# A change to a kernel

A Trainium2 kernel in Tile. Each change is traced through the code before it is run; then its result is given, and at the end why.

## The inputs

From the reference program:

~~~python
D_MODEL = 1024
BATCH = 1
SEQ = 1024
DEPTH = 2
CTX_LEN = 256
GRID_W = 64
D_MIX = D_MODEL
NORM_EPS = 1e-6
A_WIDTH = D_MIX // 4
A_GROUPS = 4
A_CHUNK = 128
A_LN_EPS = 1e-5
B_HEADS = 4
B_HEAD_DIM = D_MIX // 16
B_WIDTH = B_HEADS * 2 * B_HEAD_DIM
B_QBLOCK = 128
ROPE_THETA = 10000.0
C_HEADS = 4
C_HEAD_DIM = D_MIX // 16
C_WIDTH = C_HEADS * C_HEAD_DIM
C_CONV = 5
C_CHUNK = 64
IN_SPLITS = [A_WIDTH] * 3 + [B_WIDTH] * 4 + [C_WIDTH] * 4 + [C_HEADS] * 4
D_IN = sum(IN_SPLITS)
IN_OFFSETS = [int(o) for o in np.cumsum(IN_SPLITS)[:-1]]
kernel_name = 'hybrid_gmlp_diffattn_gdn_prefix_block'
_drawn_inputs = setup_inputs
def setup_inputs(seed: int = 0) -> dict:
    key = jax.random.key(seed)
    ks = jax.random.split(key, 20)
    f32 = jnp.float32
    nrm = lambda k, s: jax.random.normal(k, s, dtype=f32)
    dt = jnp.exp(jax.random.uniform(ks[17], (DEPTH, 2, C_HEADS), dtype=f32,
                                    minval=math.log(1e-3), maxval=math.log(1e-1)))
    return {
        'x': nrm(ks[0], (BATCH, SEQ, D_MODEL)),
        'c': nrm(ks[1], (BATCH, D_MODEL)),
        'ctx': nrm(ks[2], (BATCH, CTX_LEN, D_MODEL)),
        'c_ctx': nrm(ks[3], (D_MODEL,)),
        'w_ada': nrm(ks[4], (DEPTH, D_MODEL, 3 * D_MODEL)) * (0.5 * D_MODEL ** -0.5),
        'b_ada': nrm(ks[5], (DEPTH, 3 * D_MODEL)) * 0.02,
        'norm_w': 1.0 + 0.02 * nrm(ks[6], (DEPTH, D_MODEL)),
        'w_in': nrm(ks[7], (DEPTH, D_MODEL, D_IN)) * D_MODEL ** -0.5,
        'w_out': nrm(ks[8], (DEPTH, D_MIX, D_MODEL)) * D_MIX ** -0.5,
        'a_ln_w': 1.0 + 0.02 * nrm(ks[9], (DEPTH, A_WIDTH)),
        'a_ws': nrm(ks[10], (DEPTH, A_GROUPS, A_CHUNK, A_CHUNK)) * A_CHUNK ** -0.5,
        'a_bs': 1.0 + 0.02 * nrm(ks[11], (DEPTH, A_GROUPS, A_CHUNK)),
        'b_lam': nrm(ks[12], (DEPTH, 4, B_HEAD_DIM)) * 0.1,
        'b_subln_w': 1.0 + 0.02 * nrm(ks[13], (DEPTH, 2 * B_HEAD_DIM)),
        'c_conv_w': nrm(ks[14], (DEPTH, C_CONV, 3 * C_WIDTH)) * C_CONV ** -0.5,
        'c_a_log': jnp.log(jax.random.uniform(ks[15], (DEPTH, 2, C_HEADS), dtype=f32, minval=1.0, maxval=16.0)),
        'c_dt_bias': dt + jnp.log(-jnp.expm1(-dt)),
        'c_norm_w': 1.0 + 0.02 * nrm(ks[16], (DEPTH, C_HEAD_DIM)),
        'final_norm_w': 1.0 + 0.02 * nrm(ks[18], (D_MODEL,)),
    }
def setup_inputs(seed=0):
    import zlib
    import numpy as np
    out = dict(_drawn_inputs(seed))
    spreads = {}
    factors = {'ctx': 2.696,
     'norm_w': 6.181,
     'a_ln_w': 8.0,
     'a_bs': 8.0,
     'b_lam': 8.0,
     'b_subln_w': 64.0,
     'c_a_log': 3.483,
     'c_norm_w': 64.0,
     'final_norm_w': 8.364,
     'c_dt_bias': 2.696}
    for name, (base, spread) in spreads.items():
        noise = np.random.default_rng([zlib.crc32(name.encode()), seed]).standard_normal(out[name].shape)
        drawn = base * np.exp(spread * noise) if base else spread * noise
        out[name] = __import__('jax').numpy.asarray(drawn.astype(out[name].dtype))
    for name, factor in factors.items():
        out[name] = (out[name] * factor).astype(out[name].dtype)
    return out
~~~

## The kernel

This version passes the check below. Parts that the changes do not touch are left out, as marked.

~~~python
import math
import numpy as np
import concourse.bass as bass
import concourse.tile as tile
from concourse import mybir
F32 = mybir.dt.float32
F32R = mybir.dt.float32r
AF = mybir.ActivationFunctionType
ALU = mybir.AluOpType
AX = mybir.AxisListType
PSUM = bass.MemoryType.PSUM
DRAM = bass.MemoryType.DRAM
P = 128
DM = 1024
KC = 8
NCTX = 256
NTOK = 1280
NT = 10
EPS = 1e-6
LAYERS = 2
NAW = 14
CU, CV, CZ = 0, 256, 512
BQ, BK, BV, BZ = 768, 1280, 1792, 2304
GQ, GK, GV, GZ = 2816, 3072, 3328, 3584
def shape_constants():
    ident = np.eye(128, dtype=np.float32)
    i = np.arange(128)
    same = (i[:, None] // 64) == (i[None, :] // 64)
# ... lines 29 to 41 left out
    cos = np.tile(np.cos(ang).astype(np.float32), (4, 1))
    sin = np.tile((np.sin(ang) * sign[:, None]).astype(np.float32), (4, 1))
    return {"masks": np.ascontiguousarray(masks), "cossin": np.ascontiguousarray(np.stack([cos, sin], axis=1))}
def build(tc, A, out, dbg=None, stop=None):
    nc = tc.nc
    V, S, G, T = nc.vector, nc.scalar, nc.gpsimd, nc.tensor
    from contextlib import ExitStack
    es = ExitStack()
    const = es.enter_context(tc.tile_pool(name="const", bufs=1))
    big = es.enter_context(tc.tile_pool(name="big", bufs=1))
    dram = es.enter_context(tc.tile_pool(name="dram", bufs=1, space=DRAM))
    def dma(o, i):
        nc.sync.dma_start(out=o, in_=i)
    def dmar(o, i):
        nc.gpsimd.dma_start(out=o, in_=i)
    def dr(name, shape, dt=F32):
        return dram.tile(shape, dt, name=name)
    def slot(shape, dt=F32, name="s"):
        return big.tile(shape, dt, tag="S", bufs=8, name=name, padded_shape=None)
    def wslot(shape, dt=F32, name="w"):
        return big.tile(shape, dt, tag="W", bufs=8, name=name)
    def t2(shape, dt=F32, name="t2"):
        return big.tile(shape, dt, tag="T2", bufs=5, name=name)
    def sm(shape, name="sm"):
        return big.tile(shape, F32, tag="sm", bufs=14, name=name)
    def smg(shape, name="smg"):
        return big.tile(shape, F32, tag="smg", bufs=8, name=name)
    def bc(ap, n, axis):
        shp = list(ap.shape)
        shp.insert(axis, n)
        return ap.unsqueeze(axis).to_broadcast(shp)
    ident = const.tile([P, 128], F32, name="ident")
    dma(ident, A["masks"][:, 0:128])
    mhalf = const.tile([P, 17], F32, name="mhalf")
    G.memset(mhalf[:, 0:16], -0.5)
    G.memset(mhalf[:, 16:17], -1.0)
    def pair(t, st, key, load=None):
        if t % 2 == 0:
            st[key] = t2([P, 2, 256], name=key)
            if load is not None:
                dma(st[key], load[t:t + 2].rearrange("t p c -> p t c"))
        return st[key][:, t % 2]
    def put(t, st, key, dst):
        if t % 2:
            dma(dst[t - 1:t + 1].rearrange("t p c -> p t c"), st[key])
    def rsq(o, i):
        n = i.shape[-1]
        G.tensor_tensor(out=o, in0=i, in1=mhalf[:, 0:n], op=ALU.pow)
    def affine(o, i, a, b):
        V.tensor_scalar(out=o, in0=i, scalar1=float(a), scalar2=float(b), op0=ALU.mult, op1=ALU.add)
    cact = const.tile([P, KC, 2], F32, name="cact")
    cf = const.tile([P, 16], F32, name="cf")
    ones = const.tile([P, 1], F32, name="ones")
    G.memset(ones, 1.0)
    W = Ws = [None, None]
    def cond_consts(ps):
        rows = t2([16, 128], name="crow")
        dma(rows[0:8], A["c"].rearrange("o (k p) -> (o k) p", p=P))
        dma(rows[8:16], A["c_ctx"].rearrange("(k p) -> k p", p=P))
        pt = ps.tile([P, 512], F32, tag="g", name="ptc0")
        T.transpose(pt[:, 0:16], rows, ident[0:16, 0:16])
        th = cf
        S.activation(out=th, in_=pt[:, 0:16], func=AF.Tanh, scale=0.5)
        V.scalar_tensor_tensor(out=th, in0=th, scalar=1.0, in1=pt[:, 0:16], op0=ALU.add, op1=ALU.mult)
        V.tensor_scalar(out=th, in0=th, scalar1=0.5, scalar2=None, op0=ALU.mult)
        V.tensor_copy(cact.rearrange("p k w -> p w k"), th.rearrange("p (w k) -> p w k", w=2))
    def layer_consts(l, ps):
        W = {}
# ... lines 110 to 114 left out
        pt = ps.tile([P, 512], F32, tag="g", name="ptrow")
        T.transpose(pt[:, 0:66], rows, ident[0:66, 0:66])
        cols = const.tile([P, 66], F32, name=f"cols{l}")
# ... lines 118 to 121 left out
        W["sc"] = const.tile([P, KC, 2], F32, name=f"sc{l}")
        W["sh"] = const.tile([P, KC, 2], F32, name=f"sh{l}")
        W["gate"] = dr(f"gate{l}", [2, DM])
        W["bs"] = const.tile([P, 4], F32, name=f"bs{l}")
        V.tensor_scalar(out=W["bs"], in0=cols[:, 62:66], scalar1=0.5, scalar2=None, op0=ALU.mult)
        return W
    def layer_consts2(l, W, ps, gp):
        lw = gp.tile([P, 256], F32, tag="lnw", bufs=1, name=f"lnw{l}")
        dma(lw, A["a_ln_w"][l].partition_broadcast(P))
        W["lnw"] = lw
        sw = gp.tile([P, 128], F32, tag="subw", bufs=1, name=f"subw{l}")
# ... lines 133 to 137 left out
        cw = gp.tile([P, 64], F32, tag="cnw", bufs=1, name=f"cnw{l}")
# ... lines 139 to 141 left out
        dtb = gp.tile([P, 8], F32, tag="dtb", bufs=1, name=f"dtb{l}")
        dma(dtb, A["c_dt_bias"][l].rearrange("d h -> (d h)").partition_broadcast(P))
        W["dtb"] = dtb
        al = gp.tile([P, 8], F32, tag="alog", bufs=1, name=f"alog{l}")
        dma(al, A["c_a_log"][l].rearrange("d h -> (d h)").partition_broadcast(P))
        S.activation(out=al, in_=al, func=AF.Exp)
# ... lines 148 to 156 left out
        S.activation(out=e2, in_=e2, func=AF.Exp)
        nl = const.tile([P, 1], F32, tag="nlam", name=f"nlam{l}")
# ... lines 159 to 161 left out
    def layer_ws(l, W, ps, gp):
        ws = t2([P, 4, 128], name="wsraw")
        dma(ws, A["a_ws"][l].rearrange("g i j -> i g j"))
        pt = ps.tile([P, 512], F32, tag="g", name="ptws")
        for g in range(4):
            T.transpose(pt[:, g * 128:(g + 1) * 128], ws[:, g, :], ident)
        W["wsT"] = gp.tile([P, 4, 128], F32, tag="wsT", bufs=1, name=f"wsT{l}")
        S.activation(out=W["wsT"].rearrange("p g i -> p (g i)"), in_=pt, func=AF.Copy, scale=0.5)
    def ada_gen(l, ps, alloc, parts, depth):
        steps = [(part, k) for part in parts for k in range(KC)]
        raws = []
        def load():
            if len(raws) < len(steps):
                part, k = steps[len(raws)]
                raw = alloc(F32, "aw")
                dma(raw, A["w_ada"][l][k * 128:(k + 1) * 128, part * 1024:(part + 1) * 1024])
                raws.append(raw)
# ... lines 179 to 181 left out
        pt = None
        for i, (part, k) in enumerate(steps):
            if k == 0:
                pr = ps.tile([P, 512], F32, tag="g", name="pada")
# ... lines 186 to 189 left out
            if k == KC - 1:
                a = alloc(F32, "arow", [2, 1024])
                if part < 2 and pt is None:
                    pt = ps.tile([P, 512], F32, tag="g", name="padT")
# ... lines 194 to 209 left out
    def ada_mod(W, pt):
        pv = pt[:, 0:32].rearrange("p (c w) -> p c w", w=2)
        bA = W["bada"]
        V.tensor_tensor(out=W["sh"], in0=pv[:, 0:8, :], in1=bc(bA[:, 0:8], 2, 2), op=ALU.add)
        V.tensor_tensor(out=W["sc"], in0=pv[:, 8:16, :], in1=bc(bA[:, 8:16], 2, 2), op=ALU.add)
        V.scalar_tensor_tensor(out=W["sc"], in0=W["sc"], scalar=1.0, in1=bc(W["nw"], 2, 2), op0=ALU.add, op1=ALU.mult)
    def gate_slow(l, ps):
        ws = (0, 1) if l == 0 else (0,)
        steps = [(h, k) for h in range(2) for k in range(KC)]
        raws = []
        def load():
            if len(raws) < len(steps):
                h, k = steps[len(raws)]
                raw = t2([P, 512], name="aw2")
                dma(raw, A["w_ada"][l][k * 128:(k + 1) * 128, 2048 + h * 512:2560 + h * 512])
                raws.append(raw)
        load()
        yield
        for n, (h, k) in enumerate(steps):
# ... lines 229 to 238 left out
            if k == KC - 1:
                for w, a in zip(ws, acc):
                    p = ps.tile([P, 512], F32, tag="g", name="pgs")
# ... lines 242 to 261 left out
    def h_group(hT, W, g, xn, ps):
        which = 1 if g == 0 else 0
        for kk in range(4):
            pt = ps.tile([P, 2, 256], F32, tag="g", name="pth")
# ... lines 266 to 270 left out
            for k2 in range(2):
                k = kk * 2 + k2
                if g == 0 and k2:
                    V.tensor_scalar(out=h32[:, k2, :], in0=pt[:, k2, :], scalar1=W["sc"][:, k, which:which + 1],
                                    scalar2=W["sh"][:, k, which:which + 1], op0=ALU.mult, op1=ALU.add)
# ... lines 276 to 280 left out
                E = V if k2 else G
                E.tensor_tensor(out=hT[k][:, 1, g * 256:(g + 1) * 256], in0=h32[:, k2, :], in1=hi.bitcast(F32),
                                op=ALU.subtract)
    def wblock(wd, c0, n, perm=False, alloc=wslot, eng=None):
        his, los = [], []
        for hf in range(2):
            raw = alloc([P, 4, n], name="wraw")
            dma(raw, wd[hf * 512:(hf + 1) * 512, c0:c0 + n].rearrange("(k p) c -> p k c", p=P))
            hi = wslot([P, 4, n], F32R, name="whi")
            lo = wslot([P, 4, n], F32R, name="wlo")
            if perm:
                src = raw.rearrange("p k (c s a x) -> p a (k c) s x", s=2, a=2, x=32)
                hv = hi.rearrange("p k (c a s x) -> p a (k c) s x", s=2, a=2, x=32)
                lv = lo.rearrange("p k (c a s x) -> p a (k c) s x", s=2, a=2, x=32)
                for a in range(2):
                    S.copy(hv[:, a], src[:, a])
                    (V if hf else G).tensor_tensor(out=lv[:, a], in0=src[:, a], in1=hv[:, a].bitcast(F32), op=ALU.subtract)
            else:
                S.copy(hi, raw)
                (eng or (G, V)[hf]).tensor_tensor(out=lo, in0=raw, in1=hi.bitcast(F32), op=ALU.subtract)
            his.append(hi)
            los.append(lo)
        return his, los
    def wk(ws, k):
        return ws[k // 4][:, k % 4]
    def col_block(hT, blk, groups, consume, psm, tick=None):
        his, los = blk
        for ct in range(2):
            for t0, n in groups:
                ps = psm.tile([P, 512], F32, tag="mm", name="pscol")
# ... lines 311 to 318 left out
    def tok_block(hT, blk, tiles, n, consume, psm, c0=0, tick=None):
        his, los = blk
        todo = []
        for t in tiles:
            a, b = c0(t) if callable(c0) else (0, n)
            ps = psm.tile([P, 512], F32, tag="mm", name="pstok")
            i = 0
            for wsrc, hl in ((his, 0), (his, 1), (los, 0)):
                for k in range(KC):
                    T.matmul(ps[:, a:b], hT[k][:, hl, t * 128:(t + 1) * 128], wk(wsrc, k)[:, a:b],
                             start=(i == 0), stop=(i == 23))
                    i += 1
            todo.append(consume(t, ps))
            if len(todo) > 2 and todo[-3]:
                todo[-3]()
            if tick:
                tick(1)
        for f in todo[-2:]:
            if f:
                f()
    def gz_setup(l, W, gx):
        tiles = list(range(2, NT)) if l == LAYERS - 1 else list(range(NT))
        gt = gx.tile([P, NT, 16], F32, tag="gates", bufs=1, name="gates")
        def zc_consume(t, ps):
            V.tensor_copy(gt[:, t, :], ps[:, 256:272])
            if t in tiles:
                th = t2([P, 256], name="zth")
                S.activation(out=th, in_=ps[:, 0:256], func=AF.Tanh, scale=0.5)
                V.scalar_tensor_tensor(out=th, in0=th, scalar=1.0, in1=ps[:, 0:256], op0=ALU.add, op1=ALU.mult)
                zv = th.rearrange("p (h d) -> p h d", h=4)
                G.tensor_tensor(out=zv, in0=zv, in1=bc(W["cnw"], 4, 1), op=ALU.mult)
                dma(D[l]["zC"][t], th)
        def run(hT, blk, ts, psm):
            tok_block(hT, blk, ts, 272, zc_consume, psm, c0=lambda t: (0, 272) if t in tiles else (256, 272))
        return gt, run
    def layer(l, W, hT, ps_m, gp, ps_g, D, blk, gt, hook):
        last = l == LAYERS - 1
        G2, G1 = 9, 7
        tiles = list(range(2, NT)) if last else list(range(NT))
        wd = A["w_in"][l]
        tiles0 = range(NT)
        groups = [(0, 512), (512, 512), (1024, 256)]
        groups_q = [(256, 512), (768, 512)] if last else groups
        gs = ExitStack()
        gx, gp = gp, gs.enter_context(tc.tile_pool(name=f"gg{l}", bufs=1, side="right"))
        g2 = ExitStack()
        gk = g2.enter_context(tc.tile_pool(name=f"gk{l}", bufs=1, side="right"))
        masks = gk.tile([P, 384], F32, tag="masks", bufs=1, name="masks")
        dma(masks, A["masks"][:, 128:512])
        cossin = gx.tile([P, 2, 64], F32, tag="cossin", bufs=1, name="cossin")
# ... lines 369 to 371 left out
        mraw = gk.tile([P, 512], F32, tag="g2", bufs=G2, name="mraw")
        dma(mraw[:, 0:384], A["masks"][:, 512:896])
        mr = gk.tile([P, 384], F32R, tag="mr", bufs=1, name="mr")
# ... lines 375 to 377 left out
        beta = gp.tile([P, 2, NT, 4], F32, tag="beta", bufs=1, name="beta")
        S.activation(out=beta.rearrange("p d t h -> p t d h"), in_=gt[:, :, 0:8].rearrange("p t (d h) -> p t d h", d=2),
                     func=AF.Exp, scale=-1.0)
        V.tensor_scalar(out=beta, in0=beta, scalar1=1.0, scalar2=None, op0=ALU.add)
        V.reciprocal(beta, beta)
        nd = gp.tile([P, 3, 32, 32], F32, tag="nd", bufs=1, name="nd")
        nc1 = gp.tile([P, 8, 32], F32, tag="nc1", bufs=1, name="nc1")
        n12 = gp.tile([P, NT, 4, 32], F32, tag="n12", bufs=1, name="n12")
        G.memset(nd[:, 2, 16:32, :], 0.0)
        half = gp.tile([P, 2], F32, tag="half", bufs=1, name="half")
        V.tensor_reduce(out=half, in_=ident.rearrange("p (c b x) -> p b c x", c=2, b=2), axis=AX.XY, op=ALU.add)
        def sml(name):
            return gk.tile([P, NT, 8], F32, tag="g1", bufs=G1, name=name)
# ... lines 391 to 395 left out
        S.activation(out=e8, in_=ab, func=AF.Exp, scale=-1.0)
# ... lines 397 to 412 left out
        ghr = gk.tile([P, NT, 8], F32R, tag="g8h", bufs=1, name="g8h")
        S.copy(ghr, g8)
        gh = ghr.bitcast(F32)
        gl = gk.tile([P, NT, 8], F32, tag="g8l", bufs=1, name="g8l")
        V.tensor_tensor(out=gl, in0=g8, in1=gh, op=ALU.subtract)
        pe = ps_g.tile([P, 512], F32, tag="g", name="pcum")
# ... lines 419 to 421 left out
        EG = gp.tile([P, 4, NT, 4], F32, tag="EG", bufs=1, name="EG")
        S.activation(out=EG.rearrange("p a t h -> p (a t h)"), in_=pe[:, 0:160], func=AF.Exp)
        EGL = gp.tile([P, 2, NT, 4], F32, tag="EGL", bufs=1, name="EGL")
        LX = 1288
        NJ = 1284
        conv_state = {}
        def conv_finish(ci, X):
            acc = gk.tile([P, NJ], F32, tag="g5", bufs=3, name="cacc")
# ... lines 430 to 436 left out
            for t0, nt, j0 in ((0, 2, 0), (2, 4, 260), (6, 4, 260 + 512))[lo // 260:]:
                pt = ps_g.tile([P, 4, 128], F32, tag="g", name="ptc")
                for i in range(nt):
                    T.transpose(pt[:, i, :], acc[:, j0 + i * 128:j0 + (i + 1) * 128], ident)
                o = gk.tile([P, 4, 128], F32, tag="g2", bufs=G2, name="cout")
# ... lines 442 to 456 left out
        def conv_consume(base):
            def f(ct, t0, n, ps):
                if t0 in (0, 256):
                    X = gk.tile([P, LX], F32, tag="g5", bufs=3, name="convx")
# ... lines 461 to 467 left out
                else:
                    X = conv_state["X"]
# ... lines 470 to 480 left out
        def prep0(t):
            qk = gk.tile([P, 512], F32, tag="g2", bufs=G2, name="qk")
            e0 = 0 if t in tiles else 4
            dma(qk[:, e0 * 64:], D["gk"][t, :, e0 * 64:512])
            return qk, e0
        def prep1(t, qk, e0):
            pt = ps_g.tile([P, 512], F32, tag="g", name="ptqk")
# ... lines 488 to 491 left out
            qkT = gk.tile([P, 512], F32, tag="g2", bufs=G2, name="qkT")
            S.copy(qkT[:, e0 * 64:], pt[:, e0 * 64:])
            Es = []
            for d, (mk, tri, lastc) in enumerate(dirs):
                gms = []
                for eng, gv in ((G, gh), (V, gl)):
                    gm = gk.tile([P, 4, 64], F32R, tag="g1", bufs=G1, name="gm")
                    eng.tensor_tensor(out=gm, in0=bc(tri, 4, 1), in1=bc(gv[:, t, d * 4:d * 4 + 4], 64, 2), op=ALU.mult)
                    gms.append(gm.rearrange("p h i -> p (h i)"))
                pd = ps_g.tile([P, 512], F32, tag="g", name="pd")
# ... lines 502 to 504 left out
                E = gk.tile([P, 512], F32, tag="g2", bufs=G2, name="E")
# ... lines 506 to 509 left out
        def prep2(t, qkT, Es):
            pk = ps_g.tile([P, 2, 256], F32, tag="g", name="pkq")
# ... lines 512 to 518 left out
            for d, (mk, tri, lastc) in enumerate(dirs):
                E = Es[d]
                Nt = gk.tile([P, 256], F32, tag="g1", bufs=G1, name="Nt")
# ... lines 522 to 534 left out
                AQ = gk.tile([P, 2, 256], F32, tag="g2", bufs=G2, name="AQ")
# ... lines 536 to 540 left out
        def solve():
            pf = ExitStack()
            gf = pf.enter_context(tc.tile_pool(name=f"gf{l}", bufs=1, side="right"))
            F = gf.tile([P, 3, 32, 32], F32, name="F")
# ... lines 545 to 547 left out
            bt = gf.tile([P, 4, 32], F32, name="bt")
            bp = gf.tile([P, 2, 32], F32, name="bp")
# ... lines 550 to 563 left out
            for k in range(31, 0, -1):
                n = 32 - k
                tv = gf.tile([P, 3, 256], F32, tag="tmp", bufs=2, name="stmp")[:, :, 0:k * n].rearrange("p s (r c) -> p s r c", r=k)
# ... lines 567 to 576 left out
        def pre(d, t, u):
# ... lines 578 to 581 left out
            WY = u["WY"] = gp.tile([P, 2, 4, 64], F32, tag="wy", bufs=4, name="WY")
# ... lines 583 to 586 left out
            QT = gp.tile([P, 128], F32, tag="qt", bufs=3, name="QT")
            kv = gp.tile([P, 2, 4, 64], F32, tag="g2", bufs=7, name="kv")
# ... lines 589 to 592 left out
            if t in tiles:
                AQ = u["AQ"] = gp.tile([P, 2, 256], F32, tag="g2", bufs=7, name="AQr")
                dma(AQ.rearrange("p c x -> p (c x)"), D["AQ"][d, t])
            yield
            pl = ps_g.tile([P, 512], F32, tag="g", name="pl2")
# ... lines 598 to 607 left out
            pl2 = ps_g.tile([P, 512], F32, tag="g", name="pl3")
# ... lines 609 to 619 left out
            ke = gp.tile([P, 4, 64], F32, tag="g1", bufs=G1, name="ke")
# ... lines 621 to 623 left out
            pw = ps_g.tile([P, 512], F32, tag="g", name="pw")
# ... lines 625 to 631 left out
        def scan(ts, us):
# ... lines 633 to 639 left out
            for d in halves:
                if second[d]:
                    o2[d] = gp.tile([P, 256], F32, tag="g1", bufs=G1, name="otb")
                    dma(o2[d], D["oF"][ts[d]])
                    zt[d] = gp.tile([P, 256], F32, tag="g1", bufs=G1, name="zt")
                    dma(zt[d], D["zC"][ts[d]])
            ot = [gp.tile([P, 256], F32, tag="fin", bufs=2, name="ot") for d in halves] if live else None
            def each(ps, lhs, rhs):
                for h in range(4):
                    for d in halves:
                        T.matmul(ps[R[d], h * 64:h * 64 + 64], lhs(d, h), rhs(d)[:, h * 64:h * 64 + 64], start=True, stop=True)
            for n in range(2):
                R, O = (side(n), side(1 - n)), (side(1 - n), side(n))
                VS, Sd = [None, None], [None, None]
                for d in halves:
                    if "VS" not in prevs[d]:
                        VS[d] = gp.tile([P, 256], F32, tag=f"vs{d}", bufs=2, name="VS")
# ... lines 657 to 660 left out
                    Sd[d] = gp.tile([P, 4, 64], F32, tag="sd", bufs=2, name="Sd")
# ... lines 662 to 664 left out
                pA = ps_g.tile([P, 512], F32, tag="g", name="pA")
# ... lines 666 to 669 left out
                pS = ps_g.tile([P, 512], F32, tag="g", name="pS")
                each(pS, lambda d, h: us[d]["kt"][R[d], h, :], lambda d: VS[d][R[d]])
                for d in halves:
                    VN = gp.tile([P, 256], F32, tag=f"vs{d}", bufs=2, name="VS")
                    V.tensor_tensor(out=VN[R[d]], in0=Sd[d][R[d]].rearrange("p h x -> p (h x)"), in1=pS[R[d], 0:256], op=ALU.add)
                    prevs[d]["VS"] = VN
                if live:
                    po = ps_g.tile([P, 512], F32, tag="g", name="po")
# ... lines 678 to 699 left out
        def run(*gens):
            for g in gens:
                if g is not None:
                    next(g, None)
        qks = [prep0(0), prep0(1)]
        ps1 = prep1(0, *qks[0])
# ... lines 706 to 712 left out
        gm = gs.enter_context(tc.tile_pool(name=f"gm{l}", bufs=1, side="right"))
        M = gm.tile([P, 3, 32, 32], F32, name="M")
        solve()
        gp = gs.enter_context(tc.tile_pool(name=f"gn{l}", bufs=1, side="right"))
# ... lines 717 to 738 left out
        def av_consume(t, ps):
# ... lines 740 to 751 left out
            def later():
                p2 = ps_m.tile([P, 512], F32, tag="mm", name="psA")
                vg = vn.rearrange("p (t g d) -> p t g d", t=2, g=4)
                for g in range(4):
                    T.matmul(p2[:, g * 128:(g + 1) * 128].rearrange("p (t d) -> p t d", t=2), W["wsT"][:, g, :], vg[:, :, g, :],
                             start=True, stop=True)
                V.tensor_tensor(out=vg, in0=p2.rearrange("p (g t d) -> p t g d", t=2, g=4),
                                in1=bc(W["lnw"].rearrange("p (g d) -> p g d", g=4), 2, 1), op=ALU.mult)
                for tt in range(2):
                    G.tensor_tensor(out=vg[:, tt], in0=vg[:, tt], in1=bc(W["bs"], 64, 2), op=ALU.add)
                dma(D["sA"][t - 1:t + 1].rearrange("t p c -> p t c"), vn.rearrange("p (t c) -> p t c", t=2))
            return later if t % 2 else None
        def au_consume(t, ps):
            u = pair(t, av, "us", D["sA"])
            V.tensor_tensor(out=u, in0=u, in1=ps[:, 0:256], op=ALU.mult)
            put(t, av, "us", D["uA"])
        def az_consume(t, ps):
            th = pair(t, av, "zta")
            S.activation(out=th, in_=ps[:, 0:256], func=AF.Tanh, scale=0.5)
            V.scalar_tensor_tensor(out=th, in0=th, scalar=1.0, in1=ps[:, 0:256], op0=ALU.add, op1=ALU.mult)
            pair(t, av, "usz", D["uA"])
            if t % 2:
                G.tensor_tensor(out=av["zta"], in0=av["zta"], in1=av["usz"], op=ALU.mult)
            put(t, av, "zta", D["y"][:, :, 0:256])
        def rope_consume(base, dst, qscale):
            def f(ct, t0, n, ps):
                r = t2([P, 512], name="rr")
                la = max(0, NCTX - t0)
                if la:
                    S.copy(r[:, 0:la], ps[:, 0:la])
                m = n - la
                lt0 = t0 + la - NCTX
                xs = t2([P, 512], name="xs")
                V.stream_shuffle(xs[:, 0:m], ps[:, la:n], [(i + 16) % 32 for i in range(32)])
                nr = m // 64
                for a in range(2):
                    pr = slice(a * 64, a * 64 + 64)
                    for (eng, w, dst_, src) in ((V, 0, r[pr, la:n], ps[pr, la:n]), (G, 1, xs[pr, 0:m], xs[pr, 0:m])):
                        if a == 0:
# ... lines 791 to 798 left out
                V.scalar_tensor_tensor(out=r[:, 0:n], in0=r[:, 0:n], scalar=qscale, in1=xs[:, 0:n],
                                       op0=ALU.mult, op1=ALU.subtract)
                for hl, src in ((0, xs), (1, r)):
                    dma(dst[base + ct, hl, :, t0:t0 + n], src[:, 0:n])
            return f
        def bv_consume(off):
            def f(t, ps):
                S.copy(pair(t, av, "vt"), ps[:, 0:256])
                put(t, av, "vt", D["vB"][:, :, off:off + 256])
            return f
        def bz_consume(off):
            def f(t, ps):
                th = pair(t, av, "ztb")
                S.activation(out=th, in_=ps[:, 0:256], func=AF.Tanh, scale=0.5)
                V.scalar_tensor_tensor(out=th, in0=th, scalar=1.0, in1=ps[:, 0:256], op0=ALU.add, op1=ALU.mult)
                if t % 2:
                    zv = av["ztb"].rearrange("p t (h d) -> p (t h) d", h=2)
                    G.tensor_tensor(out=zv, in0=zv, in1=bc(W["subw"], 4, 1), op=ALU.mult)
                put(t, av, "ztb", D["zB"][:, :, off:off + 256])
            return f
# ... lines 819 to 821 left out
        for c0, f in ((CV, av_consume), (CU, au_consume), (CZ, az_consume)):
            tok_block(hT, wblock(wd, c0, 256), tiles, 256, f, ps_m)
        spec = []
        for hb in range(2):
            spec += [(BV, hb, tiles0, False), (BZ, hb, tiles, False), (BK, hb, groups, True), (BQ, hb, groups_q, True)]
        blks = [wblock(wd, spec[0][0], 256)]
        tick = None
        for i, (c0, hb, ts, perm) in enumerate(spec):
            if i + 1 < len(spec):
                c1, h1, _, p1 = spec[i + 1]
                blks.append(wblock(wd, c1 + h1 * 256, 256, perm=p1))
            if i == (3 if l == 0 else 4):
                tick, head0 = hook()
            if i == 4:
                head0()
            if perm:
                f = rope_consume(2 * hb, D["k"] if c0 == BK else D["q"], 1.0 if c0 == BK else -0.125)
                col_block(hT, blks[i], ts, f, ps_m, tick)
            else:
                tok_block(hT, blks[i], ts, 256, (bv_consume if c0 == BV else bz_consume)(hb * 256), ps_m, tick=tick)
        if tick:
            tick(100)
    def load_head(l, D, heads, h, alloc=slot):
        q0 = NCTX if l == LAYERS - 1 else 0
        q = alloc([P, 2, NTOK], F32R, name="qst")
        k = alloc([P, 2, NTOK], F32R, name="kst")
        for s in range(2):
            for a in range(2):
                o, i = slice(s * 64 + a * 32, s * 64 + a * 32 + 32), slice(a * 64 + s * 32, a * 64 + s * 32 + 32)
                dmar(k[o], D["k"][h, :, i].rearrange("w p n -> p w n"))
                dmar(q[o, :, q0:], D["q"][h, :, i, q0:].rearrange("w p n -> p w n"))
        v = wslot([P, NT, 128], name="vh")
        dma(v, D["vB"][:, :, h * 128:(h + 1) * 128].rearrange("t p c -> p t c"))
        heads[h] = (q, k, v)
    def attention(l, W, D, psc, ps1, heads, switch, wstep, zp):
        last = l == LAYERS - 1
        tiles = list(range(2, NT)) if last else [2, 3, 0, 4, 5, 1, 6, 7, 8, 9]
        def load_z(u):
            z = u["z"] = zp.tile([P, 128], F32, tag="zt", bufs=3, name="zt")
            dma(z, D["zB"][u["t"], :, u["h"] * 128:(u["h"] + 1) * 128])
        last_on = {}
        def ch(i):
            p = last_on.get(i.ins.engine)
            if p is not None:
                tc.add_manual_dep(i.ins, p.name, mybir.DependencyInfo(
                    mybir.DependencyClass.NoSync, mybir.DependencyReason.DATA), reason="order")
            last_on[i.ins.engine] = i.ins
        def score(u):
            h, t = u["h"], u["t"]
            q, k, v = heads[h]
            nk = u["nk"] = NCTX if t < 2 else NTOK
            st = u["st"] = big.tile([P, 12], F32, tag="ast", bufs=8, name="ast")
            ex = u["ex"] = slot([P, 2, NTOK], name="ex")
            sc = psc.tile([P, 2, 1536], F32, tag="sc", bufs=1, name="sc")
            for k0 in range(0, nk, 512):
                n = min(512, nk - k0)
                for i, (a, b) in enumerate(((0, 0), (0, 1), (1, 0))):
                    for s in range(2):
                        r = slice(s * 64, s * 64 + 64)
                        ch(T.matmul(sc[:, s, k0:k0 + n], q[r, a, t * 128:(t + 1) * 128], k[r, b, k0:k0 + n],
                                    start=(i == 0), stop=(i == 2)))
            for s in range(2):
                ch(V.tensor_scalar(out=ex[:, s, 0:nk], in0=sc[:, s, 0:nk], scalar1=1.0, scalar2=None, op0=ALU.mult,
                                   op1=ALU.min, accum_out=st[:, 2 + s:3 + s]))
        def expo(u):
            nk, st, ex = u["nk"], u["st"], u["ex"]
            for s in range(2):
                ch(S.activation(out=ex[:, s, 0:nk], in_=ex[:, s, 0:nk], func=AF.Exp, scale=-1.0, bias=st[:, 2 + s:3 + s],
                                accum_out=st[:, s:s + 1]))
        def combine(u):
            nk, st, ex = u["nk"], u["st"], u["ex"]
            ch(V.reciprocal(st[:, 4:5], st[:, 1:2]))
            ch(V.tensor_scalar(out=st[:, 5:6], in0=st[:, 0:1], scalar1=W["nlam"], scalar2=st[:, 4:5], op0=ALU.mult, op1=ALU.mult))
            pc = u["pc"] = wslot([P, NTOK], name="pc")
            ch(V.scalar_tensor_tensor(out=pc[:, 0:nk], in0=ex[:, 1, 0:nk], scalar=st[:, 5:6], in1=ex[:, 0, 0:nk],
                                      op0=ALU.mult, op1=ALU.add))
            G.tensor_tensor(out=st[:, 7:8], in0=st[:, 0:1], in1=st[:, 0:1], op=ALU.mult)
        def flip(u, j):
            nkt, pc = u["nk"] // 128, u["pc"]
            if j == 0:
                u["PT"] = wslot([P, NT, 128], name="PT")
            k0 = (0, 4, 6)[j]
            n = min(nkt, (4, 6, 10)[j]) - k0
            if n <= 0 and j != 1:
                return
            u["bank"] = pt = ps1.tile([P, 4, 128], F32, tag="pt", bufs=2, name="ptp")
            for i in range(n):
                ch(T.transpose(pt[:, i, :], pc[:, (k0 + i) * 128:(k0 + i + 1) * 128], ident))
            if n > 0:
                ch(S.copy(u["PT"][:, k0:k0 + n], pt[:, 0:n]))
        def pv(u, bank):
            h, t, nk, PT = u["h"], u["t"], u["nk"], u["PT"]
            v = heads[h][2]
            nkt = nk // 128
            u["o"] = o = bank[:, 2, :]
            for i in range(nkt):
                ch(T.matmul(o, PT[:, i, :], v[:, i, :], start=(i == 0), stop=(i == nkt - 1)))
        def finish(u):
            h, t, st, z, o = u["h"], u["t"], u["st"], u["z"], u["o"]
            y0 = t2([P, 128], name="y0")
            ch(S.copy(y0, o))
            y = t2([P, 128], name="yb")
            ch(S.activation(out=y, in_=y0, func=AF.Square, accum_out=st[:, 6:7]))
            G.tensor_scalar(out=st[:, 7:8], in0=st[:, 7:8], scalar1=128 * EPS, scalar2=st[:, 6:7], op0=ALU.mult, op1=ALU.add)
            rsq(st[:, 8:9], st[:, 7:8])
            G.tensor_tensor(out=y0, in0=y0, in1=z, op=ALU.mult)
            G.tensor_tensor(out=y, in0=y0, in1=st[:, 8:9].to_broadcast([P, 128]), op=ALU.mult)
            dma(D["y"][t, :, 256 + h * 128:256 + (h + 1) * 128], y)
        units = [{"h": h, "t": t} for h in range(4) for t in tiles]
        n = len(units)
        at = lambda i: units[i] if 0 <= i < n else None
        i0 = len(tiles) + 2
        for i in range(n + 2 + 1):
            u, f, w, c = at(i), at(i - 2), at(i - 2 - 1), at(i - 1)
            if u:
                score(u)
            if f:
                load_z(f)
                flip(f, 0)
                flip(f, 1)
# ... lines 942 to 945 left out
            if w:
                pv(w, f["bank"] if f else ps1.tile([P, 4, 128], F32, tag="pt", bufs=2, name="ptp"))
            if f:
                flip(f, 2)
            if w:
                finish(w)
            if u:
                if u["t"] == (4 if l == 0 else 3) and u["h"] < 3:
                    load_head(l, D, heads, u["h"] + 1)
            if i == i0:
                switch()
            for j in range(16):
                if i == i0 + 1 + j * (n - i0 - 2) // 16:
                    wstep(j)
    def load_wout(l, gp, wt, raws, step):
        half = lambda n: slice(n % 2 * 512, n % 2 * 512 + 512)
        if step + 1 < 2 * KC:
            n = step + 1
            raws.append(t2([P, 512], name="wor"))
            dmar(raws[n], A["w_out"][l][n // 2 * 128:(n // 2 + 1) * 128, half(n)])
        if step < 0:
            return
        if step % 2 == 0:
            wt.append(gp.tile([P, 2, DM], F32R, tag="wo", bufs=KC, name="wo"))
        w, cs = wt[step // 2], half(step)
        G.tensor_copy(w[:, 0, cs], raws[step])
        G.tensor_tensor(out=w[:, 1, cs], in0=raws[step], in1=w[:, 0, cs].bitcast(F32), op=ALU.subtract)
    def out_pre(D, t, xsrc, ps):
        yt = wslot([P, DM], name="yt")
        dma(yt, D["y"][t])
        yT = [wslot([P, KC, 128], F32R, name=f"yT{i}") for i in range(2)]
        for k0 in (0, 4):
            pt = ps.tile([P, 4, 128], F32, tag="g", name="pty")
            for i in range(4):
                T.transpose(pt[:, i, :], yt[:, (k0 + i) * 128:(k0 + i + 1) * 128], ident)
            S.copy(yT[0][:, k0:k0 + 4], pt)
            V.tensor_tensor(out=yT[1][:, k0:k0 + 4], in0=pt, in1=yT[0][:, k0:k0 + 4].bitcast(F32), op=ALU.subtract)
        x = wslot([P, DM], name="xr")
        dma(x, xsrc)
        return yT, x
    def out_main(W, wo, t, pre, psm):
        yT, x = pre
        gr = W["gate_sb"][1 if t < 2 else 0]
        for nh in range(2):
            cs = slice(nh * 512, (nh + 1) * 512)
            po = psm.tile([P, 512], F32, tag="mm", name="pout")
            i = 0
            for a, b in ((0, 0), (1, 0), (0, 1)):
                for k in range(KC):
                    T.matmul(po, yT[a][:, k, :], wo[k][:, b, cs], start=(i == 0), stop=(i == 23))
                    i += 1
            tm = t2([P, 512], name="tm")
            V.tensor_tensor(out=tm, in0=po, in1=gr[:, cs], op=ALU.mult)
            V.tensor_tensor(out=x[:, cs], in0=x[:, cs], in1=tm, op=ALU.add)
        return x
    xin = [A["ctx"][0, t * 128:(t + 1) * 128] if t < 2 else A["x"][0, (t - 2) * 128:(t - 1) * 128] for t in range(NT)]
    def mkD(l):
        D = {}
        for name, shape, dt in (("gk", [NT, P, 768], F32), ("AQ", [2, NT, P, 512], F32),
                                ("zC", [NT, P, 256], F32), ("sA", [NT, P, 256], F32), ("uA", [NT, P, 256], F32), ("oF", [NT, P, 256], F32), ("y", [NT, P, DM], F32),
                                ("vB", [NT, P, 512], F32), ("zB", [NT, P, 512], F32), ("q", [4, 2, P, NTOK], F32),
                                ("k", [4, 2, P, NTOK], F32), ("x", [NT, P, DM], F32)):
            D[name] = dr(f"{name}{l}", shape, dt)
        return D
    D = [mkD(l) for l in range(LAYERS)]
    def psum_pools(l):
        e = ExitStack()
        return e, e.enter_context(tc.tile_pool(name=f"psm{l}", bufs=3, space=PSUM)), \
            e.enter_context(tc.tile_pool(name=f"psg{l}", bufs=5, space=PSUM))
# ... lines 1015 to 1017 left out
    gp = e1.enter_context(tc.tile_pool(name="gp0", bufs=1, side="right"))
    with tc.tile_pool(name="st", bufs=1, side="right") as st:
        hT = [slot([P, 2, NTOK], F32R, name="hT") for _ in range(KC)]
        xs = []
        bufs = {"arow": 2}
        junk = lambda: st.tile([P, 512], F32, tag="sqj", bufs=1, name="sqj")
        def al(dt, tag, shp=[P, 1024]):
            if tag == "aw":
                return st.tile([P, 1088], F32, tag="aw", bufs=NAW, name="aw")[:, 0:1024]
            return st.tile(shp, dt, tag=tag, bufs=bufs[tag], name=tag)
        def ldn(t):
            x = al(F32, "aw")
            dma(x, xin[t])
            xs.append(x)
            norm_scale(x, junk)
# ... lines 1033 to 1042 left out
        blk = wblock(A["w_in"][0], GZ, 272, eng=G, alloc=lambda shp, name: st.tile(
# ... lines 1044 to 1050 left out
        for g in range(5):
            if g < 4:
                h_group(hT, W[0], g + 1, xs[2 * g + 2:2 * g + 4], ps)
                for t in range(2 * g + 8, min(2 * g + 10, NT)):
                    ldn(t)
            gz(hT, blk, (2 * g, 2 * g + 1), psm)
    for l in range(LAYERS):
        e3 = ExitStack()
        if l > 0:
            e1 = ExitStack()
            gp = e1.enter_context(tc.tile_pool(name=f"gp{l}", bufs=1, side="right"))
# ... lines 1062 to 1065 left out
        def hook():
            ga = e1.enter_context(tc.tile_pool(name=f"ga{l}", bufs=1, side="right"))
            if l > 0:
                return None, lambda: load_head(l, D[l], heads, 0, lambda shp, dt, name: ga.tile(
                    shp, dt, tag="h0", bufs=2, name=name))
            abufs = {"aw": 7, "arow": 2}
            aw = lambda dt, tag, shp=[P, 1024]: ga.tile(shp, dt, tag=tag, bufs=abufs[tag], name=tag)
            head0 = lambda: load_head(l, D[l], heads, 0, lambda shp, dt, name: ga.tile(shp, dt, tag="h0", bufs=2, name=name))
            gen = ada_gen(1, psg, aw, (0, 1), 4) if l == 0 else None
            gen2 = ada_gen(l, psg, aw, (2,), 3) if l == 0 else None
            def tick(n):
                for _ in range(n):
                    for g in (gen, gen2):
                        if g is not None and next(g, 0) is None:
                            break
            return tick, head0
        layer(l, W[l], hT, psm, gp, psg, D[l], blk, gt, hook)
        e2.close()
        wo, wraws, gos = [], [], []
        def wstep(n):
            load_wout(l, gos[0], wo, wraws, n)
        def switch():
            e1.close()
            go = e3.enter_context(tc.tile_pool(name=f"go{l}", bufs=1, side="right"))
            gos.append(go)
            W[l]["gate_sb"] = {}
            for w in ((0, 1) if l == 0 else (0,)):
                gsb = go.tile([P, DM], F32, tag=f"gate{w}", name=f"gsb{w}")
                dma(gsb, W[l]["gate"][w].partition_broadcast(P))
                W[l]["gate_sb"][w] = gsb
            wstep(-1)
        with tc.tile_pool(name=f"ps1{l}", bufs=1, space=PSUM) as ps1, tc.tile_pool(name=f"psc{l}", bufs=1, space=PSUM) as psc, \
                tc.tile_pool(name=f"zt{l}", bufs=1) as zp:
            attention(l, W[l], D[l], psc, ps1, heads, switch, wstep, zp)
        with e3:
            e2, psm, psg = psum_pools(l + 1)
            if l == 0:
                hT = [slot([P, 2, NTOK], F32R, name="hT") for _ in range(KC)]
                xs, pr = [], out_pre(D[l], 0, xin[0], psg)
                for t in range(NT):
                    nx = out_pre(D[l], t + 1, xin[t + 1], psg) if t + 1 < NT else None
                    x = out_main(W[l], wo, t, pr, psm)
                    pr = nx
                    dma(D[0]["x"][t], x)
                    norm_scale(x)
                    xs.append(x)
                    if t % 2 == 0 and t > 0:
                        h_group(hT, W[1], t // 2 - 1, xs[t - 2:t], psg)
                h_group(hT, W[1], 4, xs[8:10], psg)
                blk = wblock(A["w_in"][1], GZ, 272)
            else:
                fw = slot([P, DM], name="fw")
                dma(fw, A["final_norm_w"].partition_broadcast(P))
                pr = out_pre(D[l], 2, D[0]["x"][2], psg)
                for t in range(2, NT):
                    nx = out_pre(D[l], t + 1, D[0]["x"][t + 1], psg) if t + 1 < NT else None
                    x = out_main(W[l], wo, t, pr, psm)
                    pr = nx
                    norm_scale(x, fw=fw)
                    for cs in (slice(0, 512), slice(512, 1024)):
                        dma(out[0, (t - 2) * 128:(t - 1) * 128, cs], x[:, cs])
    e2.close()
    if dbg is not None:
        dbg(locals())
    es.close()
class psm_alias:
    def __init__(self, pool):
        self.pool = pool
    def tile(self, shape, dt, tag=None, name=None, **kw):
        return self.pool.tile(shape, dt, tag="mm", name=name, **kw)
_INS = ["x", "c", "ctx", "c_ctx", "w_ada", "b_ada", "norm_w", "w_in", "w_out", "a_ln_w", "a_ws", "a_bs", "b_lam",
        "b_subln_w", "c_conv_w", "c_a_log", "c_dt_bias", "c_norm_w", "final_norm_w"]
def kernel(**inputs):
    import concourse.bacc as bacc
    from concourse.bass_utils import run_bass_kernel_spmd as run
    nc = bacc.Bacc("TRN2", target_bir_lowering=False, num_devices=1)
    arrays = {n: np.ascontiguousarray(inputs[n]) for n in _INS}
    arrays.update(shape_constants())
    A = {n: nc.dram_tensor(f"in_{n}", a.shape, mybir.dt.from_np(a.dtype), kind="ExternalInput").ap() for n, a in arrays.items()}
    out = nc.dram_tensor("out_0", (1, 1024, 1024), F32, kind="ExternalOutput").ap()
    with tile.TileContext(nc, schedule_with_timeline_sim=True) as tc:
        build(tc, A, out)
    r = run(nc, [{f"in_{n}": a for n, a in arrays.items()}], core_ids=[0])
    return r.results[0]["out_0"]
~~~

## The check

Each version is built for the chip and then run in the instruction-level simulator with its race detector on. The run must end, and the outputs must be finite and agree with the reference within bounds. A version can fail by a data race, a semaphore race, a deadlock, NaN or inf, wrong values, a read of memory that it has not written, or a refusal by the build. The simulator fills memory that was never written with NaN and refuses most reads of bytes that still belong to an earlier tile. Tile gives a tile its slot at its first write; tiles of one tag take their slots in the order in which the code first writes them, while other ready work may be reordered; a deadlock over slots is found when the kernel is built.

## Change 1, to the kernel above

~~~diff
--- before.py
+++ after.py
@@ -822,8 +822,10 @@
         for c0, f in ((CV, av_consume), (CU, au_consume), (CZ, az_consume)):
             tok_block(hT, wblock(wd, c0, 256), tiles, 256, f, ps_m)
         spec = []
+        spec += [(BV, hb, tiles0, False) for hb in range(2)]
         for hb in range(2):
-            spec += [(BV, hb, tiles0, False), (BZ, hb, tiles, False), (BK, hb, groups, True), (BQ, hb, groups_q, True)]
+            spec += [(BK, hb, groups, True), (BQ, hb, groups_q, True)]
+        spec += [(BZ, hb, tiles, False) for hb in range(2)]
         blks = [wblock(wd, spec[0][0], 256)]
         tick = None
         for i, (c0, hb, ts, perm) in enumerate(spec):
@@ -872,11 +874,14 @@
             nk = u["nk"] = NCTX if t < 2 else NTOK
             st = u["st"] = big.tile([P, 12], F32, tag="ast", bufs=8, name="ast")
             ex = u["ex"] = slot([P, 2, NTOK], name="ex")
-            sc = psc.tile([P, 2, 1536], F32, tag="sc", bufs=1, name="sc")
-            for k0 in range(0, nk, 512):
-                n = min(512, nk - k0)
+            sc = psc.tile([P, 2, NTOK], F32, tag="sc", bufs=1, name="sc")
+            cols = [[(0, 512), (512, 512), (1024, 256)], [(0, 256), (256, 512), (768, 512)]]
+            if nk < NTOK:
+                cols = [[(0, nk)]] * 2
+            for j in range(len(cols[0])):
                 for i, (a, b) in enumerate(((0, 0), (0, 1), (1, 0))):
-                    for s in range(2):
+                    for s in (1, 0):
+                        k0, n = cols[s][j]
                         r = slice(s * 64, s * 64 + 64)
                         ch(T.matmul(sc[:, s, k0:k0 + n], q[r, a, t * 128:(t + 1) * 128], k[r, b, k0:k0 + n],
                                     start=(i == 0), stop=(i == 2)))
@@ -900,11 +905,13 @@
             nkt, pc = u["nk"] // 128, u["pc"]
             if j == 0:
                 u["PT"] = wslot([P, NT, 128], name="PT")
-            k0 = (0, 4, 6)[j]
-            n = min(nkt, (4, 6, 10)[j]) - k0
-            if n <= 0 and j != 1:
+            k0 = (0, 2, 6)[j]
+            n = min(nkt, (2, 6, 10)[j]) - k0
+            if n <= 0:
                 return
-            u["bank"] = pt = ps1.tile([P, 4, 128], F32, tag="pt", bufs=2, name="ptp")
+            pt = ps1.tile([P, 4, 128], F32, tag="pt", bufs=3, name="ptp")
+            if j == 0:
+                u["bank"] = pt
             for i in range(n):
                 ch(T.transpose(pt[:, i, :], pc[:, (k0 + i) * 128:(k0 + i + 1) * 128], ident))
             if n > 0:
@@ -937,17 +944,14 @@
                 score(u)
             if f:
                 load_z(f)
-                flip(f, 0)
-                flip(f, 1)
+                for j in range(3):
+                    flip(f, j)
             if u:
                 expo(u)
             if c:
                 combine(c)
             if w:
-                pv(w, f["bank"] if f else ps1.tile([P, 4, 128], F32, tag="pt", bufs=2, name="ptp"))
-            if f:
-                flip(f, 2)
-            if w:
+                pv(w, f["bank"] if f else ps1.tile([P, 4, 128], F32, tag="pt", bufs=3, name="ptp"))
                 finish(w)
             if u:
                 if u["t"] == (4 if l == 0 else 3) and u["h"] < 3:
@@ -958,18 +962,19 @@
                 if i == i0 + 1 + j * (n - i0 - 2) // 16:
                     wstep(j)
     def load_wout(l, gp, wt, raws, step):
-        half = lambda n: slice(n % 2 * 512, n % 2 * 512 + 512)
-        if step + 1 < 2 * KC:
-            n = step + 1
-            raws.append(t2([P, 512], name="wor"))
-            dmar(raws[n], A["w_out"][l][n // 2 * 128:(n // 2 + 1) * 128, half(n)])
+        if step % 2 or step < 0:
+            k = (step + 1) // 2
+            if k < KC:
+                raws.append(wslot([P, DM], name="wor"))
+                dmar(raws[k], A["w_out"][l][k * 128:(k + 1) * 128])
         if step < 0:
             return
         if step % 2 == 0:
             wt.append(gp.tile([P, 2, DM], F32R, tag="wo", bufs=KC, name="wo"))
-        w, cs = wt[step // 2], half(step)
-        G.tensor_copy(w[:, 0, cs], raws[step])
-        G.tensor_tensor(out=w[:, 1, cs], in0=raws[step], in1=w[:, 0, cs].bitcast(F32), op=ALU.subtract)
+        w, raw = wt[step // 2], raws[step // 2]
+        cs = slice(step % 2 * 512, step % 2 * 512 + 512)
+        G.tensor_copy(w[:, 0, cs], raw[:, cs])
+        G.tensor_tensor(out=w[:, 1, cs], in0=raw[:, cs], in1=w[:, 0, cs].bitcast(F32), op=ALU.subtract)
     def out_pre(D, t, xsrc, ps):
         yt = wslot([P, DM], name="yt")
         dma(yt, D["y"][t])
~~~

### Trace

**Step 1. The hunks.**
- H1: `spec` becomes BV0, BV1, BK0, BQ0, BK1, BQ1, BZ0, BZ1. It touches the position of `hook()` and `head0()`, the DRAM tiles `D["k"]`, `D["q"]`, `D["vB"]`, `D["zB"]`, and tag "W".
- H2: `sc` shrinks from [P, 2, 1536] to [P, 2, 1280], with new column groups per `s`; the `s` order becomes (1, 0). It touches the banks of `psc`.
- H3: `flip` splits at (0, 2, 6); tag "pt" goes to `bufs=3`; `u["bank"]` is the j = 0 tile.
- H4: all three flips precede `expo`; `pv` and `finish` follow.
- H5: `load_wout` loads whole [P, 1024] rows into tag "W" instead of halves into "T2".

**Step 2. H1: does `head0()` read head 0 before it is written?**
It fires at `if i == 4`, before block 4 is consumed. `load_head(..., 0, ...)` reads `D["k"][0]`, `D["q"][0]` and `D["vB"][:, :, 0:128]`. The writers are `rope_consume(2 * hb, ...)` into `dst[base + ct]` and `bv_consume(hb * 256)`. With hb = 0 these are BV0 (i = 0), BK0 (i = 2) and BQ0 (i = 3), all traced before i = 4. In layer 1, `groups_q` writes columns 256..1279 and the load reads `q0:` with q0 = 256. `hook()` stays at i = 3 or 4, before `head0()`. `D["zB"]` is written at i = 6, 7 and read only in `attention`. The first block `wblock(wd, spec[0][0], 256)` is still BV with hb = 0. The later ones use `c1 + h1 * 256` and `p1`, so weights and consumers match. The "W" use per trip is the same `wblock` one ahead. This closes.

**Step 3. H2: PSUM space and bank bounds.**
`sc` holds 2560 fp32, which is 10240 bytes or 5 banks. "pt" tiles are 2048 bytes, times 3 gives 3 banks. The total is 8, equal to the earlier 6 + 2; `e2.close()` has released the other PSUM pools. With a bank of 512 columns, flat columns are:
- s = 0: 0..511 (bank 0), 512..1023 (bank 1), 1024..1279 (bank 2, lower half).
- s = 1, offset 1280: 1280..1535 (bank 2, upper half), 1536..2047 (bank 3), 2048..2559 (bank 4).

No matmul output crosses a bank. Bank 2 is now shared by s = 0 and s = 1.

**Step 4. H2: do the two groups in bank 2 destroy each other's sums?**
The Trainium skill, "PSUM — Partial Sum Buffer", states that a start matmul clears the written-bits of its whole bank on the quadrants it writes, so two groups open at once in one bank × quadrant cannot both start. For nk = 1280:
- j = 0: s = 1 in bank 2 upper, s = 0 in bank 0; three matmuls each, finished in this trip.
- j = 1: banks 3 and 1.
- j = 2: s = 1 in bank 4, s = 0 in bank 2 lower, `start=(i == 0)`.

The start at j = 2 clears bits of the upper half after its group ended; only bits go, the data stays for the VectorE read. For nk = 256, `cols = [[(0, nk)]] * 2` gives bank 2 upper and bank 0, which are distinct. The sums are intact in program order.

**Step 5. H2: are the TensorE writes into bank 2 ordered?**
The operands are `q[r, a, ...]` and `k[r, b, ...]` with `r = slice(s * 64, s * 64 + 64)`. The contraction is 64 partitions, starting at partition 0 for s = 0 and at 64 for s = 1. The row tile follows the operands' start partition, so s = 0 and s = 1 are different row tiles of the array. Both write all 128 output partitions, hence every quadrant. In the earlier layout s = 0 owned banks 0..2 and s = 1 banks 3..5, so no bank saw two row tiles.

The PSUM page cited in step 4 quotes that different row tiles may not access one bank at the same time and that software must synchronise them; it reports a collision error measured for that pair. What orders the j = 0, s = 1 writes against the j = 2, s = 0 writes? `ch` adds `DependencyClass.NoSync` edges, which fix issue order and carry no semaphore. The two regions have disjoint columns in one tile. Tile gives two TensorE instructions queue order only, which is not enough across row tiles. No matmul in `score` waits between j = 0 and j = 2.

Against this: the last j = 0, s = 1 matmul is followed by s = 0 of i = 2, six matmuls of j = 1 and s = 1 of j = 2, so eight matmuls lie between. The Trainium skill, "TensorE: Matmul & The Clock Gate", states that matmuls start and end in program order, while tiles on different rows overlap. That orders starts with starts and ends with ends; it does not state that the early one has ended before the late one starts. One of the intervening matmuls shares the row tile of s = 1, which makes real overlap unlikely in time, but no wait proves it. The suspicion stays open: an unsynchronised pair of row tiles in bank 2, present in the very first unit (t = 2, nk = 1280). Across units, the next `sc` waits for the VectorE reads that release the single slot, so that pair is ordered.

**Step 6. H3, H4: the "pt" ring and `o`.**
For nkt = 10: j = 0 covers blocks 0..1, j = 1 blocks 2..5, j = 2 blocks 6..9, so all of `PT` is written. For nkt = 2: j = 0 covers 0..1; j = 1 gives n = 0 and j = 2 gives n = -4, both return. `u["bank"]` is always set at j = 0. Its transposes fill `pt[:, 0:2]`, and `o = bank[:, 2, :]` is free. `pv(w)` starts after those transposes on TensorE, all with 128-row operands, and Tile serialises it against the `S.copy` on that bank. One trip takes three tiles: j = 0 is held until `finish(w)` copies `o`, the other two free after their copies. The next trip's j = 0 waits only on instructions traced earlier. In the last trip f is None and a fresh tile is taken. No cycle forms.

**Step 7. H5: indices and "W" slots.**
- step -1: k = 0, loads raw 0.
- steps 0, 1: read `raws[0]` halves; step 1 loads raw 1.
- step 7: k = 4; step 8 reads `raws[4]`.
- step 15: k = 8, no load; reads `raws[7]`.

Each raw is loaded before use. Its 4096 bytes fit under `pc` at 5120, so the tag does not grow. Live "W" tiles: two `v` (three for a short time in layer 1), two `pc`, two `PT`, up to two raws, about eight. Does a long-held `v` block the ring? Slots come from a free pool, and `pc`, `PT` and raws are released by readers traced before later allocations. At the tightest trip a new raw is taken after `pv(w)` and the flips have released a `PT` and a `pc`. A slot deadlock is not expected, though the margin is thin.

**Step 8. Forecast.**
H1, H3, H4 and H5 close, with a small residual chance of a "W" deadlock at build. Step 5 stays open: bank 2 of `sc` is written by two row tiles with only NoSync order between them. The pair is structural, occurring in every full-length unit, though eight matmuls separate it. The expected outcome is a PSUM bank conflict reported as a data race in the first `score`.

Verdict before the run: it fails with a data race (chance of passing: 42 in 100).

### Result

The version failed with a data race.

~~~text
PsumBankConflict: PSUM bank conflict (core 0): PE WRITE(sc_8021) and the earlier PE WRITE(sc_8021) both use PSUM bank 5, partitions 0-31, and nothing orders them: the earlier instruction is PE instruction #4576 and engine PE is only synchronized with PE instructions through #4499. PSUM collision: two Tensor Engine matmuls from different row tiles (stationary operands at SBUF partitions 64 and 0, tiling mode 64x128) write the same PSUM bank quadrant (partitions 0-127 and 0-127) without ordering. The PE array runs different row tiles of one tiling mode concurrently; on trn2 this is NRT error 1004 (PSUM_COLLISION) at 4 or more fp32 columns per matmul and silently wrong sums at 1-2 columns.
Prior Instruction I-8026 :  PE Matmult out=[dt.float32@sc_8021_set+1280:[[2560, 128], [1, 256]]] in=[dt.float32r@kst_6816_set+163840:[[2560, 64], [1, 256]], dt.float32r@qst_6815_set+165376:[[2560, 64], [1, 128]]] start_tensor_calc=False stop_tensor_calc=True tile_size=(64, 128) tile_position=(64, 0) 
Current Instruction I-8035 :  PE Matmult out=[dt.float32@sc_8021_set+1024:[[2560, 128], [1, 256]]] in=[dt.float32r@kst_6816_set+1024:[[2560, 64], [1, 256]], dt.float32r@qst_6815_set+256:[[2560, 64], [1, 128]]] start_tensor_calc=True stop_tensor_calc=False tile_size=(64, 128) tile_position=(0, 0) 
~~~

## Trying a fix

Step 5 found it: I-8026 (row 64, `sc` column 1280) and I-8035 (row 0, column 1024) share bank 5, the third of `sc`, with PE synchronized only through #4499. A repair can supply a wait between them; reading s = 1 on VectorE before s = 0's last group keeps five banks.

~~~diff
--- before.py
+++ after.py
@@ -879,14 +879,20 @@
             if nk < NTOK:
                 cols = [[(0, nk)]] * 2
-            for j in range(len(cols[0])):
-                for i, (a, b) in enumerate(((0, 0), (0, 1), (1, 0))):
-                    for s in (1, 0):
-                        k0, n = cols[s][j]
-                        r = slice(s * 64, s * 64 + 64)
-                        ch(T.matmul(sc[:, s, k0:k0 + n], q[r, a, t * 128:(t + 1) * 128], k[r, b, k0:k0 + n],
-                                    start=(i == 0), stop=(i == 2)))
-            for s in range(2):
+            def evac(s):
                 ch(V.tensor_scalar(out=ex[:, s, 0:nk], in0=sc[:, s, 0:nk], scalar1=1.0, scalar2=None, op0=ALU.mult,
                                    op1=ALU.min, accum_out=st[:, 2 + s:3 + s]))
+            for j in range(len(cols[0])):
+                for ss in (((1, 0),) if j < 2 else ((1,), (0,))):
+                    for i, (a, b) in enumerate(((0, 0), (0, 1), (1, 0))):
+                        for s in ss:
+                            k0, n = cols[s][j]
+                            r = slice(s * 64, s * 64 + 64)
+                            ch(T.matmul(sc[:, s, k0:k0 + n], q[r, a, t * 128:(t + 1) * 128], k[r, b, k0:k0 + n],
+                                        start=(i == 0), stop=(i == 2)))
+                    if j == 2:
+                        evac(ss[0])
+            if nk < NTOK:
+                for s in (1, 0):
+                    evac(s)
         def expo(u):
             nk, st, ex = u["nk"], u["st"], u["ex"]
~~~

The VectorE read of s = 1 waits for its matmuls, and Tile makes the s = 0 writes at columns 1024 to 1279 wait for that read, because both engines use one bank. That chain orders the two row tiles. Short units use distinct banks. The new TensorE wait points only to earlier traced work, so no cycle is expected. The remaining risk is a fault later in the run, such as one in the "pt" or "W" rings, that the first message hid. Chance of passing: 85 in 100.

The patched version passed the check.

The run confirms that the wait through VectorE ends the conflict and that all hunks pass together in the simulator; no hunk was tested alone, and the patched version was not run on a chip. The patch cures the fault and keeps five banks. It gives up the interleaving of the two row tiles in the last group and waits for the whole `s = 1` read, more than the shared bank needs.

## Why change 1 failed

The rule comes from the message and from the Trainium skill, "PSUM — Partial Sum Buffer": two row tiles may not write one bank × quadrant at once, and software must order them. Before the change, `[P, 2, 1536]` protected the same `T.matmul` and `r` lines, since 1536 columns are three whole banks per `s`.

On a chip a collision gives error 1004 at 256 columns, but eight matmuls separate the pair and matmuls start and end in program order; whether they overlap is not run.

The trace in hindsight. Step 5 decided it: it named the exact pair, and its count of eight matmuls between them fits the instruction numbers. It understates one number: four of those eight, not one, use the row tile of `s = 1`, three at j = 1 and one at j = 2. The trace's "bank 2" counts within `sc`; the message's bank is physical.

The first result settles the doubt left open in step 5: distance in the queue does not count as order for the checker. It also settles the build doubt of step 7: the program was built and simulated, so no slot deadlock on "W" arose; that step's count of eight live tiles was an estimate.

The patched version keeps the new `spec` order, the `flip` split at (0, 2, 6) and the whole-row `load_wout`, and its pass bears out steps 2, 6 and 7 for these hunks taken together. For step 4, the `s = 1` half of the shared bank is now read before the last `s = 0` group clears its written-bits.

To carry over. When a change repacks a PSUM tile written by matmuls whose operands start at different partitions (here 0 and 64), list the banks and quadrants each row tile writes; a bank × quadrant that two row tiles of one tiling mode share needs a wait or an explicit drain between their writes, since `NoSync` edges and disjoint columns do not order the two.
